# A change to a kernel

A Trainium2 kernel in Tile. Each change is traced through the code before it is run; then its result is given, and at the end why.

## The inputs

From the reference program:

~~~python
D_MODEL = 1024
BATCH = 1
SEQ = 512
DEPTH = 2
HEAD_DIM = 64
N_TOK_HEADS = 12
N_KV_HEADS = 3
GQA_GROUP = N_TOK_HEADS // N_KV_HEADS
N_MEM_HEADS = 4
N_MEM = 256
Q_W = N_TOK_HEADS * HEAD_DIM
KV_W = N_KV_HEADS * HEAD_DIM
QM_W = N_MEM_HEADS * HEAD_DIM
IN_W = Q_W + 2 * KV_W + QM_W
MIX_WIDTH = Q_W + QM_W
D_FF = -(-8 * D_MODEL // (3 * 256)) * 256
N_MIXERS = 3
BLOCK = 128
A_RADIUS = 128
C_GROUPS = ((128, 1), (512, 4), (2048, 16))
ROPE_THETA = 500000.0
ROPE_DIMS = HEAD_DIM // 4
AXIAL_THETA = 10000.0
GRID_W = 64
EPS = 1e-6
N_A = (DEPTH + 2) // N_MIXERS
N_B = (DEPTH + 1) // N_MIXERS
ATTN_SCALE = HEAD_DIM ** -0.5
kernel_name = 'hybrid_interleaved_window_axial_dilated_encoder'
_drawn_inputs = setup_inputs
def setup_inputs(seed: int = 0) -> dict:
    key = jax.random.key(seed)
    ks = jax.random.split(key, 14)
    nrm = jax.random.normal
    f32 = jnp.float32
    return {
        'x': nrm(ks[0], (BATCH, SEQ, D_MODEL), f32),
        'mem': nrm(ks[1], (BATCH, N_MEM, D_MODEL), f32),
        'mem_norm_g': 1.0 + 0.02 * nrm(ks[2], (D_MODEL,), f32),
        'w_in': nrm(ks[3], (DEPTH, D_MODEL, IN_W), f32) * D_MODEL ** -0.5,
        'w_mem_kv': nrm(ks[4], (DEPTH, D_MODEL, 2 * QM_W), f32) * D_MODEL ** -0.5,
        'w_o': nrm(ks[5], (DEPTH, MIX_WIDTH, D_MODEL), f32) * MIX_WIDTH ** -0.5,
        'g_mix_pre': 1.0 + 0.02 * nrm(ks[6], (DEPTH, D_MODEL), f32),
        'g_mix_post': 1.0 + 0.02 * nrm(ks[7], (DEPTH, D_MODEL), f32),
        'attn_sink': 0.5 * nrm(ks[8], (N_A, N_TOK_HEADS), f32),
        'qk_norm_g': 1.0 + 0.02 * nrm(ks[9], (N_B, 2, HEAD_DIM), f32),
        'w_gate_up': nrm(ks[10], (DEPTH, D_MODEL, 2 * D_FF), f32) * D_MODEL ** -0.5,
        'w_down': nrm(ks[11], (DEPTH, D_FF, D_MODEL), f32) * D_FF ** -0.5,
        'g_ffn_pre': 1.0 + 0.02 * nrm(ks[12], (DEPTH, D_MODEL), f32),
        'g_ffn_post': 1.0 + 0.02 * nrm(ks[13], (DEPTH, D_MODEL), f32),
    }
def setup_inputs(seed=0):
    import zlib
    import numpy as np
    out = dict(_drawn_inputs(seed))
    spreads = {}
    factors = {'mem_norm_g': 4.064,
     'attn_sink': 64.0,
     'qk_norm_g': 8.0,
     'g_ffn_pre': 2.764,
     'g_ffn_post': 3.769}
    for name, (base, spread) in spreads.items():
        noise = np.random.default_rng([zlib.crc32(name.encode()), seed]).standard_normal(out[name].shape)
        drawn = base * np.exp(spread * noise) if base else spread * noise
        out[name] = __import__('jax').numpy.asarray(drawn.astype(out[name].dtype))
    for name, factor in factors.items():
        out[name] = (out[name] * factor).astype(out[name].dtype)
    return out
~~~

## The kernel

This version passes the check below. Parts that the changes do not touch are left out, as marked.

~~~python
import bisect
import itertools
from contextlib import ExitStack, nullcontext
import numpy as np
import concourse.bass as bass
from concourse import mybir
F32 = mybir.dt.float32
F32R = mybir.dt.float32r
BF16 = mybir.dt.bfloat16
AF = mybir.ActivationFunctionType
OP = mybir.AluOpType
AX = mybir.AxisListType
P = 128
S = 512
NT = S // P
D = 1024
KD = D // P
DEPTH = 2
NH = 12
NG = 3
NMH = 4
HD = 64
# ... lines 23 to 29 left out
NFILL = 3
URGENT = 150
HH, HL, LH = range(3)
FIRST = ((0, 0, HH), (0, 1, HH), (0, 0, LH), (0, 1, LH), (0, 0, HL), (0, 1, HL), (1, 0, HH), (1, 1, HH), (1, 0, HL), (1, 1, HL),
         (0, 2, HH), (1, 2, HH), (0, 2, LH), (0, 3, HH), (1, 3, HH), (0, 3, LH), (1, 0, LH), (1, 1, LH), (1, 2, LH),
         (1, 3, LH), (0, 2, HL), (1, 2, HL), (0, 3, HL), (1, 3, HL))
LATE = {2: 1.2, ("r", 0): 1.05, ("r", 1): 1.3, 3: 2.2, ("r", 2): 2.4, ("r", 3): 3.4, ("m", 0): 4.5, ("m", 1): 5,
# ... lines 37 to 44 stand in the diff
    return v.transpose(1, 0, 2).reshape(P, nk * nc_)
AXIAL = np.concatenate([np.arange(0, 16), np.arange(32, 48), np.arange(16, 32), np.arange(48, 64)])
def _pack(w_in, w_mem_kv, w_o, w_gate_up, w_down):
    wkv = np.empty((DEPTH, 4, P, 768), np.float32)
    wq = np.empty((DEPTH, 4, 2, P, 1024), np.float32)
    wm = np.empty((DEPTH, 4, P, 1024), np.float32)
# ... lines 51 to 57 stand in the diff
    w_in[1, :, :qk] = w_in[1][:, cols]
    for l in range(DEPTH):
        for u in range(4):
            wkv[l, u] = _unit_layout(w_in[l], 2 * u, 2, 768, 384)
            wm[l, u] = _unit_layout(w_mem_kv[l], 2 * u, 2, 0, 512)
        for c in range(4):
            c0 = 256 * c if c < 3 else 1152
            for u in range(2):
                wq[l, c, u] = _unit_layout(w_in[l], 4 * u, 4, c0, 256)
        for h in range(2):
            for u in range(KD // 2):
                wo[l, h, u] = _unit_layout(w_o[l], 2 * u, 2, 512 * h, 512)
# ... lines 70 to 76 stand in the diff
    return dict(wkv=wkv, wq=wq, wm=wm, wo=wo, wgu=wgu, wd=wd, ws=ws)
def _columns(g):
    return np.ascontiguousarray(g.reshape(-1, KD, P).transpose(2, 0, 1).reshape(P, -1))
def _tables():
    ident = np.eye(P, dtype=np.float32)
    r = np.arange(P)[:, None]
    c = np.arange(P)[None, :]
    mask = np.zeros((P, 3 * P), np.float32)
    mask[:, :P] = np.where(c >= r, 0.0, BIG)
    mask[:, 2 * P:] = np.where(c <= r, 0.0, BIG)
    def tab(pos, n, theta):
        e = (np.arange(0, n, 2, dtype=np.float32) / np.float32(n)).astype(np.float64)
        inv = (np.float64(theta) ** -e).astype(np.float32)
        ang = (pos.astype(np.float32)[:, None] * inv[None, :]).astype(np.float64)
        return np.cos(ang).astype(np.float32), np.sin(ang).astype(np.float32)
    pos = np.arange(S)
# ... lines 93 to 95 left out
    ta = np.stack([np.concatenate([ca, ca], 1), np.concatenate([-sa, sa], 1)])
    tb = np.stack([np.concatenate([cr, cc, cr, cc], 1), np.concatenate([-sr, -sc, sr, sc], 1)])
    ta = ta.reshape(2, NT, P, 16).transpose(2, 0, 1, 3).reshape(P, -1)
    tb = tb.reshape(2, NT, P, 64).transpose(2, 0, 1, 3).reshape(P, -1)
    return dict(ident=ident, mask=mask, ropea=np.ascontiguousarray(ta), ropeb=np.ascontiguousarray(tb))
def _rows(ap, n):
    return bass.AP(tensor=ap.tensor, offset=ap.offset, ap=[[0, P], [1, n]])
def carve(pool, name, ks):
    t = pool.tile([P, 256 * sum(ks) + 64], F32R, tag=name, name=name, bufs=1)
    cut = [(FORM + 256 * sum(ks[:i]), 256 * k) for i, k in enumerate(ks)]
    v = [t[:, a:a + n].rearrange("p (k n) -> p k n", n=256) for a, n in cut]
    return [v[i:i + 2] for i in range(0, len(v), 2)]
class Forms:
    def __init__(self, trunk, keep, tmp):
        self.tr, self.nc = trunk, trunk.nc
        self.a1, self.a22 = carve(keep, "a1", [KD, KD, 4, 4])
        (self.a21,) = carve(tmp, "a21", [4, 4])
        self.as1 = tmp.tile([P, KD, 256], F32, tag="as1", name="as1", bufs=1)
        self.tmp, self.s, self.left = tmp, None, []
    def new_s(self):
        sf = [[self.tr.rows(q, z, "sf") for z in range(2)] for q in range(2)]
        self.s = {n: [sf[i // 2][z][:, :, i % 2 * 256:i % 2 * 256 + 256] for z in range(2)]
                  for i, n in enumerate(("nS1", "S2", "S3", "S4"))}
    def plain(self, z, k, q):
        return self.a1[z][:, k] if q == 0 else (self.a21, self.a22)[k // 4][z][:, k % 4]
    def form(self, name, z, k):
        if name in ("A11", "A12"):
            return self.a1[z][:, k + 4 * (name == "A12")]
        return self.a22[z][:, k] if name == "A22" else self.s[name][z][:, k]
    def turn(self, t, h):
        tr, nc = self.tr, self.nc
        q, c = t // 2, slice(t % 2 * P, t % 2 * P + P)
        if q and self.s is None:
            self.new_s()
        for b in range(2):
# ... lines 131 to 138 left out
            dst = (self.a21, self.a22)[b]
# ... lines 140 to 147 left out
    def finish(self, z):
        tr, v = self.tr, self.nc.vector
        with tr.tc.issue_after(self.last[0]), tr.tc.issue_after(self.last[1]):
            for c, a21, a22 in self.left[z:z + 1]:
                s1, s2, s3, s4 = [self.temp(f"s{i}") for i in (1, 2, 3, 4)]
                v.tensor_sub(s1, a22, a21)
                v.scalar_tensor_tensor(s2, s1, -1.0, self.as1[:, :4, c], op0=OP.mult, op1=OP.subtract)
                v.tensor_sub(s3, self.as1[:, :4, c], a21)
                v.scalar_tensor_tensor(s4, s2, -1.0, self.as1[:, 4:, c], op0=OP.mult, op1=OP.subtract)
                for n, x in (("S2", s2), ("nS1", s1), ("S3", s3), ("S4", s4)):
                    tr.split(self.s[n][0][:, :, c], self.s[n][1][:, :, c], x)
    def temp(self, tag, n=1):
        return self.tmp.tile([P, 4, P], F32, tag="t" + tag, name=tag, bufs=n)
class Trunk:
    def __init__(self, tc, a):
        self.tc, self.nc, self.a, self.nraw, self.more, self.early = tc, tc.nc, a, 0, None, {}
        self.pairs, self.todo, self.stores = {}, [], []
    def pool(self, stack, name, side="left", **kw):
        return stack.enter_context(self.tc.tile_pool(name=name, bufs=1, side=side, reuse_waits="tile", **kw))
# ... lines 167 to 174 left out
    def psum(self, stack, name):
        return stack.enter_context(self.tc.tile_pool(name=name, bufs=1, space=bass.MemoryType.PSUM,
                                                      reuse_waits="tile"))
    def ahead(self):
        if self.stores:
            for dst, src in self.stores:
                self.nc.sync.dma_start(dst, src)
            self.stores = []
        elif self.todo:
            name, *at = self.todo.pop(0)
            pair = self.unit(self.a[name][tuple(at)])
            self.pairs[(name, *at)] = [self.dram.tile([P, 1024], F32, name="pair", tag="_".join(map(str, (name, z, *at))))
                                       for z in range(2)]
            self.stores = [(self.pairs[(name, *at)][z], pair[z].bitcast(F32)) for z in range(2)]
    def unit(self, src, side=0, pool=None, parts=1, put=None, x=0, dst=None, key=None, g=None, raw=None, pair=None, early=None):
        nc, n = self.nc, src.shape[-1]
        own = raw or self.early.pop(early, None)
        if pair in self.pairs:
            def fetch():
                dst[key] = [self.whl.tile([P, 1024], F32R, tag=z, name=f"w{z}", bufs=4) for z in ("hi", "lo")]
                for z in range(2):
                    nc.sync.dma_start(dst[key][z].bitcast(F32), self.pairs[pair][z])
            put(x, fetch)
            return
        def load():
            raw = own or self.raw()
            hi, lo = [(pool or self.whl).tile([P, 1024], F32R, tag=z, name=f"w{z}", bufs=4) for z in ("hi", "lo")]
            if not own:
                nc.sync.dma_start(raw[:, :n], src)
            return raw, hi, lo
        def part(t, c0, c1):
            raw, hi, lo = t
            if g is None:
                self.split(hi[:, c0:c1], lo[:, c0:c1], raw[:, c0:c1], side)
                return
            m = n // g.shape[1]
            for k in range(c0 // m, c1 // m):
                c = slice(k * m, k * m + m)
                if side & 1:
                    nc.gpsimd.tensor_scalar(raw[:, c], raw[:, c], g[:, k:k + 1], 1.0, op0=OP.mult, op1=OP.mult)
                else:
                    self.split_scaled(hi[:, c], lo[:, c], raw[:, c], g[:, k:k + 1], side)
            if side & 1:
                self.split(hi[:, c0:c1], lo[:, c0:c1], raw[:, c0:c1], side)
        if put is None:
            t = load()
            for z in range(parts):
                part(t, z * n // parts, (z + 1) * n // parts)
            return t[1:]
        box = []
        def first():
            box.append(load())
            dst[key] = box[0][1:]
            part(box[0], 0, n // NPART)
        put(x, first)
        for z in range(1, NPART):
            put(x + z / 4, lambda z=z: part(box[0], z * n // NPART, (z + 1) * n // NPART))
    def raw(self):
# ... lines 233 to 235 left out
        return self.wraw.tile([P, 1024], F32, tag="raw", name="raw", bufs=3)
    def side(self, l, key, u):
        return PACE[l][key][u]
    def mm3(self, out, lh, ll, rh, rl, first, last):
        mm = self.nc.tensor.matmul
        mm(out, lh, rh, start=first, stop=False)
        mm(out, lh, rl, start=False, stop=False)
        mm(out, ll, rh, start=False, stop=last)
    def split(self, hi, lo, src, pool=0):
        nc = self.nc
        if pool & 2:
            a = nc.gpsimd.tensor_scalar(hi, src, 1.0, 1.0, op0=OP.mult, op1=OP.mult)
        else:
            a = nc.scalar.activation(hi, src, AF.Copy)
        if pool & 1:
            b = nc.gpsimd.tensor_tensor(lo, src, hi.bitcast(F32), op=OP.subtract)
        else:
            b = nc.vector.tensor_sub(lo, src, hi.bitcast(F32))
        return a.ins, b.ins
    def urgent(self):
        return self.tc.high_priority(URGENT)
    def split_scaled(self, hi, lo, src, r, pool=0):
# ... lines 258 to 262 left out
        nc.vector.scalar_tensor_tensor(lo, src, r, hi.bitcast(F32), op0=OP.mult, op1=OP.subtract)
# ... lines 264 to 318 left out
        w, ps = {}, []
# ... lines 320 to 360 left out
    def rope_a(self, x, t, n):
        v = self.nc.vector
        tmp = self.core.tile([P, 4, 16], F32, tag="rt", name="rt", bufs=2)
# ... lines 364 to 368 left out
    def rope_b(self, x, t, n, z):
        nc = self.nc
        v = nc.vector
        sq = self.core.tile([P, 4, HD], F32, tag="rt", name="sq", bufs=2)
# ... lines 373 to 377 left out
        tmp = self.core.tile([P, 4, HD], F32, tag="rt", name="rt", bufs=2)
        gc, gs = self.gt[:, z, 0, t], self.gt[:, z, 1, t]
# ... lines 380 to 384 left out
    def rope(self, l, x, t, n, z):
        return self.rope_b(x, t, n, z) if l else self.rope_a(x, t, n)
    def kv_pieces(self, l):
# ... lines 388 to 392 left out
        def prod(t, st, u, which=None):
# ... lines 394 to 406 left out
            if u == 3 and which in (None, HL):
# ... lines 408 to 411 left out
                ins = nc.scalar.activation(kx[:, :NG], kv[:, 0], AF.Copy, scale=r).ins
# ... lines 413 to 424 left out
        for t in range(NT):
            st = {}
            steps = [z[1:] for z in FIRST if z[0] == t] if l == 0 and t < 2 else [(u,) for u in range(4)]
# ... lines 428 to 441 left out
                st["ps"] = self.ps.tile([P, 512], F32, tag="acc", name="ps", bufs=2)
# ... lines 443 to 477 left out
    def score(self, hd, i):
# ... lines 479 to 493 left out
        src = s
        if sink is not None:
# ... lines 496 to 499 left out
            src = p
# ... lines 501 to 507 left out
    def score_mem(self, hd, i):
# ... lines 509 to 520 left out
        nc.vector.tensor_reduce(nm[:, i:i + 2], s, axis=AX.X, op=OP.min)
        for z in range(2):
# ... lines 523 to 525 left out
            hd["p"].append(p)
        if i == 2:
            self.normalise(hd)
    def normalise(self, hd):
# ... lines 530 to 536 left out
        for z, (k0, k1) in enumerate(hd["rng"]):
            n = (k1 - k0) * P
            self.pooled = nc.gpsimd.tensor_scalar(hd["p"][z][:, :n], hd["p"][z][:, :n], rd[:, z:z + 1], 1.0,
                                                  op0=OP.mult, op1=OP.mult)
    def turn(self, hd, j):
# ... lines 542 to 545 left out
        for z, i in enumerate(qs):
# ... lines 547 to 550 left out
        self.split(th[:, :m], tl[:, :m], tp[:, :m])
        hd[j] = (qs[0] * P, (qs[-1] + 1) * P, th[:, :m].rearrange("p a b -> p (a b)"),
                 tl[:, :m].rearrange("p a b -> p (a b)"))
    def value(self, hd, j):
        nc = self.nc
        if j == 0:
            hd["o"] = self.ps.tile([P, S], F32, tag="pv", name="o", bufs=1)
        o, hg = hd["o"], hd["hg"]
        c0, c1, th, tl = hd[j]
        last = j == hd["nk"] - 1
        nc.tensor.matmul(o[:, c0:c1], hd["v"](j), th, start=(j == 0), stop=False, skip_group_check=True)
        nc.tensor.matmul(o[:, c0:c1], hd["v"](j), tl, start=False, stop=last, skip_group_check=True)
        if not last:
            return
        odd = hg % 2
        here = slice(HD, P) if odd else slice(0, HD)
        there = slice(0, HD) if odd else slice(HD, P)
# ... lines 568 to 586 stand in the diff
        if l == 0:
            self.mask = self.core.tile([P, 3 * P], F32, name="mask", tag="mask")
            self.loads()
            nc.sync.dma_start(self.mask, self.a["mask"])
        self.pbufs = (3 * P, 15) if l == 0 else (4 * P, 12)
        qT, mk, items, count = {}, {}, [], itertools.count()
        def put(x, f):
            bisect.insort(items, (x, next(count), f), key=lambda z: (-z[0], -z[1]))
        def lay(tiles, x0, dx, lag, due, at=None):
            for t, (prods, last, *mid) in enumerate(tiles):
                for u, f in enumerate(prods):
                    put(x0 + (t + u / len(prods) if at is None or t >= len(at) else at[t][u]) * dx, f)
                for f in mid:
                    put(min(x0 + (t + 1) * dx + 0.15, due(t) - 0.002), f)
                put(min(x0 + (t + 1) * dx + lag, due(t) - 0.001), last)
# ... lines 602 to 610 left out
        def heads():
            for hg in range(NH + NMH):
                c, h = divmod(hg, 4)
                hd = dict(hg=hg, q=lambda c=c, h=h: qT[c][:, h], sink=hg if l == 0 and c < 3 else None)
# ... lines 615 to 626 left out
                for j in range(hd["nk"]):
                    x = x0 + (pc["lag"] + j * pc["jstep"] if c < 3 else pc["hlag"] + j * pc["hjstep"])
                    put(x, lambda hd=hd, j=j: self.turn(hd, j))
                    put(x + pc["vlag" if c < 3 else "hvlag"], lambda hd=hd, j=j: self.value(hd, j))
        if l == 0:
            put(-0.5, lambda: nc.gpsimd.tensor_scalar(self.nsink, self.sink, -1.0, 1.0, op0=OP.mult, op1=OP.mult))
# ... lines 633 to 636 left out
        for z, key in enumerate(list(late)):
            at = pc["late"] + z - (len(late) - 1) if l else LATE[key]
# ... lines 639 to 660 left out
    def post_norm(self, t, og, y, e, ss, gn, resid, dst, rs, h=None):
# ... lines 662 to 688 left out
    def heads_out(self, l, put, xw, xs, x0, dx):
        self.nbank = 0
        self.wo, self.po, self.th = {}, [], {}
        for u in range(4):
            self.unit(self.a["wo"][l, 0, u], self.side(l, "owm", u), put=put, x=xw[u], dst=self.wo, key=u,
                      pair=("wo", l, 0, u))
        def part(k):
# ... lines 696 to 698 left out
            self.split(self.th[k // 4][0][:, k % 4], self.th[k // 4][1][:, k % 4], self.tok[:, k],
                       self.side(l, "tw", k))
        def prod(k, t):
            if t == len(self.po):
                self.po.append(self.bank())
                if t == 2:
                    self.held = self.turns.pop()
# ... lines 706 to 713 left out
    def mix_out(self, l, forms, resid, dst):
        a, nc = self.a, self.nc
        g, gn = self.gain(a["g_mix_post"][l], "gpost"), self.gain(a["g_ffn_pre"][l], "gpre")
        po = self.po + [self.bank() for _ in range(NT - NFILL)]
        self.turns.insert(1, self.held)
        w1 = []
        for u in range(4):
# ... lines 721 to 723 left out
            w1.append(self.unit(a["wo"][l, 1, u], parts=WPART, side=self.side(l, "owm", 4 + u)))
        ss, e, y = [], [], []
        for t in range(NT):
            ss.append(self.small.tile([P, 2], F32, tag="ss2", name="ss2", bufs=4))
            y.append(self.npool.tile([P, D], F32, tag=f"y{t}", name="y", bufs=1))
            self.mean_square(po[t], ss[t][:, 0:1], self.junk())
            e.append(self.first_half(ss[t][:, 0:1]))
            nc.vector.tensor_mul(y[t][:, :512], po[t], g[:, :512])
        late = {}
        for t in range(NT):
            ps = self.bank()
            for k in range(KD):
                if t == NT - 1 and k == KD // 2:
                    late.pop(1)()
                self.prod(ps, self.heads, KD, k, t, w1[k // 2])
            if t == 2:
                late.pop(0)()
            self.mean_square(ps, ss[t][:, 1:2], self.junk())
            nc.vector.tensor_mul(y[t][:, 512:], ps, g[:, 512:])
            h = self.npool.tile([P, D], F32, tag="h", name="h", bufs=2)
            self.post_norm(t, [y[t][:, 512 * z:512 * z + 512] for z in range(2)], y[t], e[t], ss[t][:, 1:2], gn, resid,
# ... lines 745 to 765 stand in the diff
            c = slice(z * 512, z * 512 + 512)
            self.mm3(ps, get(0, k, t), get(1, k, t), wu[0][:, c], wu[1][:, c], k == 0, k == len(fs) - 1)
    def tagged(self, tag, name="ps"):
        if tag == "s":
            self.turns.append(self.turns.pop(0))
            return self.ps.tile([P, 512], F32, tag=self.turns[-1], name=name, bufs=1)
        return self.ps.tile([P, 512], F32, tag=tag, name=name, bufs={"acc": 2, "pv": 1, "t": 2}[tag])
    def ffn_out(self, get, w, fs, o, head, gpost, gpre, resid, dst, rs):
# ... lines 774 to 777 left out
        nu = len(fs) // 2
        def join(ps, t, h):
            c = slice(512 * h, 512 * h + 512)
            nc.vector.tensor_add(o[t][:, c], o[t][:, c], ps)
            self.mean_square(o[t][:, c], ss[:, t, h:h + 1], self.junk())
            if h == 0:
                e.append(self.first_half(ss[:, t, 0:1]))
            nc.vector.tensor_mul(o[t][:, c], o[t][:, c], g[:, c])
        def ending(t):
            og = self.npool.tile([P, 512], F32, tag="og", name="og", bufs=1)
            s2 = self.small.tile([P, 2], F32, tag="ss2", name="ss2", bufs=4)
            for z in range(2):
                ps = self.tagged(("acc", "s")[z])[:, :256]
                for u in range(nu):
                    for k in (2 * u, 2 * u + 1):
                        c = slice((k % 2) * 512 + 256 * z, (k % 2) * 512 + 256 * z + 256)
                        self.mm3(ps, get(0, k, t), get(1, k, t), wu[u][0][:, c], wu[u][1][:, c], k == 0, k == len(fs) - 1)
                c = slice(512 + 256 * z, 768 + 256 * z)
                nc.vector.tensor_add(o[t][:, c], o[t][:, c], ps)
                self.mean_square(o[t][:, c], s2[:, z:z + 1], self.junk()[:, :256])
                if z == 0:
                    nc.gpsimd.tensor_tensor(e[t], e[t], s2[:, :1], op=OP.add)
                nc.vector.tensor_mul(og[:, 256 * z:256 * z + 256], o[t][:, c], g[:, c])
            return og, s2[:, 1:2]
        e, ps = [], head["ps"]
        for u in range(nu):
# ... lines 804 to 810 stand in the diff
        if rs is not None:
            self.new_hT()
        late = {}
        for t in range(NT):
            if rs is None and t == NT - 1:
                og, last = ending(t)
                self.post_norm(t, [o[t][:, :512], og], o[t], e[t], last, gn, resid, dst, rs)
                break
            ps = self.tagged(("s", "pv", "acc", "acc")[t])
            for u in range(nu):
                self.down_prod(ps, get, fs, u, t, wu[u])
            if rs is not None and t >= 2:
                late.pop(t - 2)()
            if rs is not None and t == NT - 1:
                self.wkv = [self.unit(self.a["wkv"][1, u]) for u in range(4)]
            join(ps, t, 1)
            late[t] = self.post_norm(t, [o[t][:, 512 * z:512 * z + 512] for z in range(2)], o[t], e[t], ss[:, t, 1:2],
                                     gn, resid, dst, rs)
# ... lines 829 to 831 left out
    def ffn(self, l, pools, forms, late, done):
        nc = self.nc
        f32r = lambda pool, shape, tag, n=1: pool.tile(shape, F32R, tag=tag, name=tag, bufs=n)
        F, o, gu, tmp = {}, [], pools["gu"], None
        w, raw, st, turn, kept, forms_due, ends = {}, {}, {}, {}, {}, [], {}
        def units(f):
            w[f] = [self.unit(self.a["wgu"][l, f, b]) for b in range(2)]
        def plain(f, b, q, pg):
            c = slice(256 * q, 256 * q + 256)
            for k in range(KD):
                s = slice(k * P, (k + 1) * P)
                self.mm3(pg[b][:, c], w[f][b][0][:, s], w[f][b][1][:, s], forms.plain(0, k, q), forms.plain(1, k, q),
                         k == 0, k == KD - 1)
        def hidden(i, n=S):
            return [f32r(pools["f"], [P, n], f"f{z}{i}") for z in range(2)]
        def signed(pair, c, src):
            nc.scalar.activation(pair[0][:, c], src, AF.Copy, scale=-1.0)
            return nc.vector.scalar_tensor_tensor(pair[1][:, c], src, -1.0, pair[0][:, c].bitcast(F32), op0=OP.mult,
                                                  op1=OP.subtract).ins
# ... lines 851 to 857 stand in the diff
            def low():
                nc.vector.tensor_sub(s[:, a], s[:, a], s[:, b])
                signed(p, b, s[:, a])
                kept[i] = s
            def high():
                q = i - HALF
                r, x = kept.pop(q), temp("q")
                nc.vector.tensor_add(x[:, b], s[:, b], r[:, a])
                nc.vector.tensor_sub(x[:, a], s[:, b], r[:, b])
                F["S12", q] = v = hidden(2 * HALF + q)
                self.split(v[0], v[1], x)
                nc.vector.tensor_sub(r[:, a], s[:, a], x[:, b])
# ... lines 870 to 882 stand in the diff
        def temp(tag, n=512):
            return tmp.tile([P, n], F32, tag=tag, name=tag, bufs={"c": 2, "s": 2, "k": HALF}.get(tag, 1))
# ... lines 885 to 891 stand in the diff
            nc.vector.scalar_tensor_tensor(s, s, -1.0, pg[1], op0=OP.mult, op1=OP.mult)
            keep_hidden(f, s, f, 0)
        def pair(f, key, src, n=1024):
            hi, lo = [self.whl.tile([P, 1024], F32R, tag=z, name=f"w{z}", bufs=4) for z in ("hi", "lo")]
            self.split(hi[:, :n], lo[:, :n], src)
            st[f][key] = (hi, lo)
        def wide(tag):
# ... lines 899 to 905 stand in the diff
        def add(dst, src):
            queue(nc.gpsimd, dst, src, accum_op=OP.add, max_dma_last_dim=4096)
        def load_far(f):
            sa, sb = self.a["wgu"][l, f, 0], self.a["wgu"][l, f, 1]
            ru, rb = wide("ru"), wide("rb")
            st[f] = dict(ru=ru, rb=rb)
            queue(nc.sync, ru[:, :512], sb[:, :512])
            queue(nc.sync, rb, sb)
            add(ru[:, :512], sa[:, :512])
            add(rb[:, :512], sb[:, 512:])
        def prep_a(f):
            st.setdefault(f, {})
            src = self.a["wgu"][l, f]
            ra = self.wraw.tile([P, 1024], F32, tag="raw", name="raw", bufs=3)
            nc.sync.dma_start(ra, src[0])
            raw[f] = ra
            if not far(f):
                rb = st[f]["rb"] = wide("rb")
                nc.sync.dma_start(rb, src[1])
            pair(f, "a", ra)
        def load_b(f):
            rb = st[f]["rb"]
            ru = st[f]["ru"] if far(f) else wide("ru")
            with self.tc.issue_after(forms.last[1] if f == 3 else self.flo) if f > 2 else nullcontext():
                if not far(f):
                    nc.vector.tensor_add(ru[:, :512], raw[f][:, :512], rb[:, :512])
                    nc.vector.tensor_add(rb[:, :512], rb[:, :512], rb[:, 512:])
                nc.vector.tensor_add(ru[:, 512:], ru[:, :512], rb[:, 512:])
            st[f]["ru"] = ru
        def prep_c(f):
            ru, rb = st[f]["ru"], st[f]["rb"]
            pair(f, "c", ru)
        def prep_b(f):
            pair(f, "b", st[f]["rb"])
        def prep_d(f):
            nc.vector.tensor_add(raw[f][:, 512:], raw[f][:, 512:], st[f]["ru"][:, 512:])
            pair(f, "d", raw[f][:, 512:], 512)
        def seven(f, out, key, z, form, start):
            wh, wl = st[f][key]
            for k in range(4):
                s = slice((4 * z + k) * P, (4 * z + k + 1) * P)
                mm = nc.tensor.matmul
                rh, rl = forms.form(form, 0, k), forms.form(form, 1, k)
# ... lines 949 to 951 left out
        def copy(f, tag, src):
            st[f][tag] = temp(tag, 256)
            nc.scalar.activation(st[f][tag], src, AF.Copy)
        def p1(f):
            st[f]["x"] = self.tagged("s")[:, :256]
            seven(f, st[f]["x"], "a", 0, "A11", True)
# ... lines 958 to 964 left out
        def body(f, pos, nxt, nxt2, nxt3, lot, fill, begin):
            d = st[f]
            x = d["x"]
            seven(f, x, "c", 1, "S2", False)
# ... lines 969 to 972 left out
            if nxt is not None:
                load_b(nxt)
                prep_c(nxt)
                p1(nxt)
            else:
                fill[0]()
            seven(f, x, "b", 1 - 1, "S3", False)
            c = d["cc"] = temp("c")
            nc.vector.tensor_add(c[:, 256:], x, d["p5"])
            if nxt is not None:
                p2(nxt)
            else:
                fill[1]()
            if nxt2 is not None:
                prep_a(nxt2)
            if nxt3 is not None and far(nxt3):
                load_far(nxt3)
            begin(nxt, nxt2)
            seven(f, y, "b", 1, "S4", False)
            nc.vector.tensor_add(c[:, :256], y, d["u2"])
            if nxt is not None:
                prep_b(nxt)
            due()
            seven(f, x, "d", 0, "A22", False)
# ... lines 997 to 999 left out
            keep_hidden(f, s, pos, lot)
            if nxt is not None:
                prep_d(nxt)
            st.pop(f)
        pgs = []
        for f in range(2):
            units(f)
            pgs.append([self.bank() for _ in range(2)])
            for b in range(2):
                plain(f, b, 0, pgs[f])
                if f == 0 and b == 1:
                    late.pop(2)()
                if f == 1 and b == 0:
                    late.pop(3)()
        pools["norm"].close()
        ff = pools["ff"]
        pools["f"] = self.pool(ff, f"f{l}")
        op = self.pool(ff, f"o{l}")
        o = [op.tile([P, D], F32, tag=f"o{t}", name="o", bufs=1) for t in range(NT)]
# ... lines 1019 to 1029 stand in the diff
        def load_block(main, *src, rs=None):
            t = [main, rs or tmp.tile([P, 512], F32, tag="rs", name="rs", bufs=4)]
            for z, x in enumerate(t):
                for n, y in enumerate(src):
                    y = y[z] if isinstance(y, list) else y[:, 1024 * z:1024 * z + x.shape[-1]]
                    if n == 0:
                        queue(nc.sync, x, y)
                    else:
                        add(x, y)
            return t
        def pairs(t):
            out = []
            for x in t:
                n = x.shape[-1]
                hi, lo = [self.whl.tile([P, 1024], F32R, tag=z, name=f"w{z}", bufs=4) for z in ("hi", "lo")]
# ... lines 1045 to 1054 stand in the diff
                mm(ps[t], ll, rh, start=False, stop=i == HALF - 1, skip_group_check=True)
        BY_ROW = [(i, t) for t in range(2) for i in range(HALF)]
        BY_UNIT = [(0, 0), (1, 0), (0, 1), (1, 1), (2, 0), (2, 1)]
        def out_of(ps, row, col, less=False):
            for t in range(2):
# ... lines 1060 to 1066 stand in the diff
                h["b21"] = load_block(wide("rb"), b21)
            elif step == 1:
                h["t2"] = load_block(wide("ru"), b22, h["t1"])
            elif step == 2:
                h["t3"] = load_block(wide("rb"), b12, b22)
            else:
                m, rs = wide("rb"), tmp.tile([P, 512], F32, tag="rs", name="rs", bufs=4)
                h["t4"] = load_block(wide("rb"), b21, h["t2"])
                h["b22"] = load_block(m, b22, rs=rs)
        def down_begin(h):
# ... lines 1077 to 1113 stand in the diff
            prep_a(gs[1])
            if far(gs[2]):
                load_far(gs[2])
            p1(gs[0])
# ... lines 1118 to 1151 stand in the diff
    def start(self, mkp):
        nc, a = self.nc, self.a
        late = {}
        with ExitStack() as st:
            tmp = self.pool(st, "memtmp", side="right")
            rs, self.rm = self.new_rs(), self.new_rs()
            self.new_hT()
            ident, gcol = self.ident, self.gcol
            nc.scalar.dma_start(gcol, a["gcol"])
            zero = tmp.tile([P, 512], BF16, tag="zero", name="zero", bufs=1)
            nc.vector.memset(zero, 0.0)
            busy = lambda n: [nc.tensor.matmul(idle, zero[:, :P], zero, start=True, stop=True) for _ in range(n)]
# ... lines 1164 to 1166 left out
            xT = [turned("xT") for _ in range(2)]
            raw = [tmp.tile([P, 768], F32, tag="wkv", name="raw", bufs=4) for _ in range(4)]
            nc.scalar.dma_start(raw[0], a["wkv"][0, 0])
            nc.sync.dma_start(xT[0][:, :4], a["xT"][0, 0])
            nc.sync.dma_start(raw[1], a["wkv"][0, 1])
# ... lines 1172 to 1174 left out
            for u in range(2, 4):
                nc.sync.dma_start(raw[u], a["wkv"][0, u])
            nc.sync.dma_start(self.cst, a["cst"])
            self.scale_rows(rs, by_row=True)
            def parts(t, qs=range(2)):
                c = slice(t * P, t * P + P)
# ... lines 1181 to 1183 left out
            def mem_parts(m):
                c = slice(m * P, m * P + P)
# ... lines 1186 to 1190 left out
            for u in range(4):
                self.wkv.append(self.unit(a["wkv"][0, u], side=self.side(0, "kw", u), raw=raw[u], parts=1 if u > 1 else 2))
# ... lines 1193 to 1195 left out
            nc.scalar.activation(self.identr, ident, AF.Copy)
        rows, mT, mh, last = {}, [], [], []
        def queued(dst, src):
            with self.tc.issue_after(last[-1]) if last else nullcontext():
                last.append(nc.sync.dma_start(dst, src).ins)
# ... lines 1201 to 1204 left out
        def turn(t):
# ... lines 1206 to 1211 left out
        def raw(name, u, src):
# ... lines 1213 to 1226 left out
        def mem_rows():
            for m in range(2):
                mh.append(mkp.tile([P, D], F32, tag=("kma", "kmb")[m], name="mh", bufs=1))
# ... lines 1230 to 1235 left out
        scr = lambda: self.core.tile([P, S], F32, tag="tmp", name="scr", bufs=2)
# ... lines 1237 to 1246 left out
    def run(self):
        tc, nc, a = self.tc, self.nc, self.a
        with ExitStack() as top:
# ... lines 1250 to 1255 left out
            dram = self.dram = top.enter_context(tc.tile_pool(name="dram", bufs=1, space=bass.MemoryType.DRAM))
# ... lines 1257 to 1265 left out
            self.gt = glob.tile([P, 2, 2, NT, HD], F32, name="gt")
# ... lines 1267 to 1275 left out
            for l in range(DEPTH):
                last = l == DEPTH - 1
# ... lines 1278 to 1294 left out
                forms = Forms(self, self.pool(keep, f"keep{l}", side="right"),
# ... lines 1296 to 1304 left out
                get, fs, o, head = self.ffn(l, pools, forms, late, keep.close)
# ... lines 1306 to 1319 left out
def kernel(x, mem, mem_norm_g, w_in, w_mem_kv, w_o, g_mix_pre, g_mix_post, attn_sink,
# ... lines 1321 to 1325 left out
    ins = dict(x=x, mem=mem, mem_norm_g=mem_norm_g, g_mix_pre=g_mix_pre, g_mix_post=g_mix_post,
               attn_sink=attn_sink, qk_norm_g=qk_norm_g, g_ffn_pre=g_ffn_pre, g_ffn_post=g_ffn_post)
    ins = {k: arr(v) for k, v in ins.items()}
# ... lines 1329 to 1346 left out
~~~

## The check

Each version is built for the chip and then run in the instruction-level simulator with its race detector on. The run must end, and the outputs must be finite and agree with the reference within bounds. A version can fail by a data race, a semaphore race, a deadlock, NaN or inf, wrong values, a read of memory that it has not written, or a refusal by the build. The simulator fills memory that was never written with NaN and refuses most reads of bytes that still belong to an earlier tile. Tile gives a tile its slot at its first write; tiles of one tag take their slots in the order in which the code first writes them, while other ready work may be reordered; a deadlock over slots is found when the kernel is built.

## Change 1, to the kernel above

~~~diff
--- before.py
+++ after.py
@@ -37,8 +37,8 @@
         "rows": 4, ("rm", 0): 6, ("rm", 1): 6.2}
 FORM = 12
 PLACE = (128, dict(hT=22, th=0, sf=28)), (48, dict(hT=6, th=48, sf=FORM))
-LOTS = ((0, 8), (8, 14), (14, 22))
-SEVEN, HALF = 1, 3
+LOTS = ((0, 2), (2, 8), (8, 14), (14, 22))
+SEVEN, HALF = (1, 2), 3
 PACE = [{'lag': 1.692, 'vlag': 0.479, 'jstep': 0.213, 'kstep': 0.375, 'klag': 0.742, 'qoff': [0.212, 0.126, 0.099], 'qlag': 1.02, 'late': 0.6, 'moff': -0.235, 'mdur': 0.562, 'mlag': 0.697, 'kw': [0, 0, 0, 0], 'mw': [2, 1, 1, 0], 'qw': [0, 0, 0, 1, 3, 3, 3, 3], 'hoff': 0, 'ow': [10.3, 10.8, 12.2, 13.2], 'ox': 11.4, 'od': 0.3, 'hstep': 0.872, 'hlag': 1.742, 'hjstep': 0.135, 'hvlag': 0.751, 'owm': [0, 0, 0, 0, 0, 0, 0, 0], 'q0step': 0.27, 'q0off': -0.032, 'q0lag': 0.919, 'm0off': -0.078, 'm0dur': 0.002, 'm0lead': 1.887, 'mlead': 1.201, 'qlead': 0.921, 'q0lead': 1.555, 'qstep': 1.002, 'tw': [0, 0, 0, 0, 0, 0, 0, 0], 'h2off': 0}, {'lag': 1.824, 'vlag': 0.535, 'jstep': 0.218, 'kstep': 0.777, 'klag': 1.715, 'qoff': [-0.027, -0.162, -0.027], 'qlag': 1.189, 'late': 2.15, 'moff': -0.088, 'mdur': 0.384, 'mlag': 1.205, 'kw': [0, 0, 0, 0], 'mw': [0, 0, 0, 0], 'qw': [0, 0, 0, 0, 0, 3, 1, 1], 'hoff': 0, 'ow': [10.2, 10.7, 12.2, 13.2], 'ox': 11.3, 'od': 0.3, 'hstep': 0.946, 'hlag': 1.847, 'hjstep': 0.295, 'hvlag': 0.568, 'owm': [0, 0, 0, 0, 0, 0, 0, 0], 'q0step': 0.718, 'q0off': -0.018, 'q0lag': 1.136, 'm0off': -1.059, 'm0dur': 0.171, 'm0lead': 2.465, 'mlead': 3.162, 'qlead': 1.895, 'q0lead': 1.42, 'qstep': 0.998, 'tw': [0, 0, 0, 0, 0, 0, 0, 0], 'h2off': 0.016}]
 def _unit_layout(w, k0, nk, c0, nc_):
     v = w[k0 * P:(k0 + nk) * P, c0:c0 + nc_].reshape(nk, P, nc_)
@@ -51,7 +51,7 @@
     wo = np.empty((DEPTH, 2, KD // 2, P, 1024), np.float32)
     wgu = np.empty((DEPTH, NF, 2, P, 1024), np.float32)
     wd = np.empty((DEPTH, 2, NF // 2, P, 1024), np.float32)
-    ws = np.empty((DEPTH, 2, 2, P, HALF * 512), np.float32)
+    ws = np.empty((DEPTH, len(SEVEN), 2, 2, P, HALF * 512), np.float32)
     qk = NH * HD + NG * HD
     cols = (np.arange(0, qk, HD)[:, None] + AXIAL[None, :]).reshape(-1)
     w_in = w_in.copy()
@@ -70,7 +70,8 @@
             for u in range(NF // 2):
                 wd[l, h, u] = _unit_layout(w_down[l], 2 * u, 2, 512 * h, 512)
             for z in range(2):
-                ws[l, z, h] = _unit_layout(w_down[l], LOTS[SEVEN][0] + HALF * z, HALF, 512 * h, 512)
+                for n, c in enumerate(SEVEN):
+                    ws[l, n, z, h] = _unit_layout(w_down[l], LOTS[c][0] + HALF * z, HALF, 512 * h, 512)
         for f in range(NF):
             for b in range(2):
                 wgu[l, f, b] = _unit_layout(w_gate_up[l], 0, KD, b * DFF + f * P, P)
@@ -568,19 +569,23 @@
         tmp = self.core.tile([P, S], F32, tag="tmp", name="tmp", bufs=2)
         nc.scalar.activation(tmp[here], o[there], AF.Copy)
         nc.vector.tensor_add(self.tok[here, hg // 2], o[here], tmp[here])
-    def axial(self, buf):
+    def axial(self, buf, queue, ends):
         nc, a = self.nc, self.a
         rt = buf[:, :2 * NT * HD].rearrange("p (a t d) -> p a t d", a=2, d=HD)
         g = buf[:, 2 * NT * HD:2 * NT * HD + 2 * HD].rearrange("p (z d) -> p z d", d=HD)
-        nc.sync.dma_start(buf[:, :2 * NT * HD], a["ropeb"])
-        nc.sync.dma_start(buf[:, 2 * NT * HD:2 * NT * HD + 2 * HD], _rows(a["qk_norm_g"], 2 * HD))
-        nc.gpsimd.tensor_scalar(g[:, 0], g[:, 0], -(HD ** -0.5), 1.0, op0=OP.mult, op1=OP.mult)
+        queue(nc.sync, buf[:, :2 * NT * HD], a["ropeb"])
+        queue(nc.sync, buf[:, 2 * NT * HD:2 * NT * HD + 2 * HD], _rows(a["qk_norm_g"], 2 * HD))
+        with self.tc.issue_after(ends[nc.gpsimd]):
+            last = nc.gpsimd.tensor_scalar(g[:, 0], g[:, 0], -(HD ** -0.5), 1.0, op0=OP.mult, op1=OP.mult).ins
         for z in range(2):
-            nc.gpsimd.tensor_mul(self.gt[:, z, 0], rt[:, 0], g[:, z, None, :].to_broadcast([P, NT, HD]))
+            with self.tc.issue_after(last):
+                last = nc.gpsimd.tensor_mul(self.gt[:, z, 0], rt[:, 0], g[:, z, None, :].to_broadcast([P, NT, HD])).ins
             for h in range(2):
                 o, i = slice(32 * h, 32 * h + 32), slice(32 - 32 * h, 64 - 32 * h)
-                nc.gpsimd.tensor_mul(self.gt[:, z, 1, :, o], rt[:, 1, :, o],
-                                     g[:, z, None, i].to_broadcast([P, NT, 32]))
+                with self.tc.issue_after(last):
+                    last = nc.gpsimd.tensor_mul(self.gt[:, z, 1, :, o], rt[:, 1, :, o],
+                                                g[:, z, None, i].to_broadcast([P, NT, 32])).ins
+        ends[nc.gpsimd] = last
     def mixer(self, l, mkp, late, tokp):
         nc = self.nc
         pc = PACE[l]
@@ -745,21 +750,6 @@
                            dst, None, h)
             late[t] = lambda t=t, h=h: forms.turn(t, h)
         return late
-    def down(self, get, w, fs, c, o, head=None):
-        nc = self.nc
-        for h in range(2):
-            ps = head["ps"] if h == 0 else [self.tagged(z) for z in ("s", "pv", "acc", "acc")]
-            for u in range(len(fs) // 2):
-                wu = head["w"] if (h, u) == (0, 0) else self.unit(w[h, fs[0] // 2 + u])
-                for t in range(0 if h or u else 2, NT):
-                    self.down_prod(ps[t], get, fs, u, t, wu)
-                self.ahead()
-            for t in range(NT):
-                z = o[t][:, 512 * h:512 * h + 512]
-                if c == 0:
-                    nc.scalar.activation(z, ps[t], AF.Copy)
-                else:
-                    nc.vector.tensor_add(z, z, ps[t])
     def down_prod(self, ps, get, fs, u, t, wu):
         for z in range(2):
             k = 2 * u + z
@@ -804,7 +794,8 @@
             wu = head["w"] if u == 0 else self.unit(w[0, fs[0] // 2 + u])
             for t in range(0 if u else 2, NT):
                 self.down_prod(ps[t], get, fs, u, t, wu)
-            self.ahead()
+                if t % 2:
+                    self.ahead()
         for t in range(NT):
             join(ps[t], t, 0)
         wu = [self.unit(w[1, fs[0] // 2 + u]) for u in range(nu)]
@@ -851,7 +842,7 @@
         def keep_hidden(f, s, i, lot):
             p = F[f] = hidden(i)
             a, b = slice(0, 256), slice(256, 512)
-            if lot != SEVEN or i >= HALF:
+            if lot not in SEVEN or i >= HALF:
                 self.flo = signed(p, slice(0, 512), s)
             else:
                 self.flo = signed(p, a, s[:, a])
@@ -870,13 +861,13 @@
                 if q % 2 == 0:
                     F["S4", q // 2] = hidden(3 * HALF + q // 2, 512 if q < HALF - 1 else 256)
                 signed(F["S4", q // 2], (a, b)[q % 2], r[:, a])
-            if lot == SEVEN:
+            if lot in SEVEN:
                 forms_due.append(low if i < HALF else high)
         def due():
             while forms_due:
                 forms_due.pop(0)()
-        def block(name, z, i, t):
-            f0 = LOTS[SEVEN][0]
+        def block(lot, name, z, i, t):
+            f0 = LOTS[lot][0]
             key, h = {"A11": (f0 + i, 0), "S3": (f0 + i, 1), "A12": (f0 + HALF + i, 0), "A22": (f0 + HALF + i, 1),
                       "S1": (("S12", i), 0), "S2": (("S12", i), 1), "S4": (("S4", i // 2), i % 2)}[name]
             return F[key][z][:, 256 * h + P * t:256 * h + P * t + P]
@@ -885,7 +876,7 @@
         def product(f):
             if f < 2:
                 return o[2 + f][:, :512]
-            return temp("k" if 0 <= f - LOTS[SEVEN][0] < HALF else "s")
+            return temp("k" if any(0 <= f - LOTS[c][0] < HALF for c in SEVEN) else "s")
         def act(f, pg):
             s = product(f)
             nc.scalar.activation(s, pg[0], AF.Silu)
@@ -899,7 +890,7 @@
             n = turn[tag] = turn.get(tag, -1) + 1
             return (gx if n % 3 == 2 else gu).tile([P, 1024], F32, tag=tag, name=tag, bufs=1 if n % 3 == 2 else 2)
         def far(f):
-            return 1 < f - LOTS[SEVEN][0] < 2 * HALF
+            return any(1 < f - LOTS[c][0] < 2 * HALF for c in SEVEN)
         def queue(eng, *args, **kw):
             with self.tc.issue_after(ends[eng]) if eng in ends else nullcontext():
                 ends[eng] = eng.dma_start(*args, **kw).ins
@@ -1019,11 +1010,24 @@
         for f in range(2):
             for b in range(2):
                 plain(f, b, 1, pgs[f])
+            if f == 1:
+                raw0 = wide("ru")
+                nc.sync.dma_start(raw0, self.a["wd"][l][0, 0])
+                w0 = [self.unit(self.a["wd"][l][0, 0], raw=raw0), self.unit(self.a["wd"][l][1, 0])]
             act(f, pgs[f])
             if f == 0:
                 forms.finish(0)
                 prep_a(2)
                 forms.finish(1)
+        get = lambda z, k, t: F[k][z][:, t * P:(t + 1) * P]
+        for h, tags in enumerate(("t t acc acc", "pv s s acc")):
+            ps = [self.tagged(z) for z in tags.split()]
+            for k in range(2):
+                c = slice(512 * k, 512 * k + 512)
+                for t in range(NT):
+                    self.mm3(ps[t], get(0, k, t), get(1, k, t), w0[h][0][:, c], w0[h][1][:, c], k == 0, k == 1)
+            for t in range(NT):
+                nc.scalar.activation(o[t][:, 512 * h:512 * h + 512], ps[t], AF.Copy)
         pools["forms"].close()
         extra = ExitStack()
         tmp, gx = self.pool(extra, f"ft{l}"), self.pool(extra, f"gx{l}")
@@ -1045,10 +1049,10 @@
                 self.split(hi[:, :n], lo[:, :n], x)
                 out.append((hi, lo))
             return out
-        def times(ps, name, pr, steps, fresh):
+        def times(ps, h, name, pr, steps, fresh):
             mm = nc.tensor.matmul
             for i, t in steps:
-                lh, ll = block(name, 0, i, t), block(name, 1, i, t)
+                lh, ll = block(h["lot"], name, 0, i, t), block(h["lot"], name, 1, i, t)
                 rh, rl = [pr[i // 2][z][:, i % 2 * 512:i % 2 * 512 + 512] for z in range(2)]
                 mm(ps[t], lh, rh, start=fresh and i == 0, stop=False, skip_group_check=True)
                 mm(ps[t], lh, rl, start=False, stop=False, skip_group_check=True)
@@ -1060,7 +1064,7 @@
                 z = o[2 * row + t][:, 512 * col:512 * col + 512]
                 (nc.vector.tensor_sub if less else nc.vector.tensor_add)(z, z, ps[t])
         def down_load(h, step):
-            (b11, b12), (b21, b22) = [[self.a["ws"][l, z, n] for n in range(2)] for z in range(2)]
+            (b11, b12), (b21, b22) = [[self.a["ws"][l, SEVEN.index(h["lot"]), z, n] for n in range(2)] for z in range(2)]
             if step == 0:
                 h["b11"] = load_block(self.wraw.tile([P, 1024], F32, tag="raw", name="raw", bufs=3), b11)
                 h["t1"] = load_block(wide("ru"), b11, b12)
@@ -1077,37 +1081,58 @@
             h["x"] = [self.tagged("acc"), self.tagged("acc")]
             h["w"] = pairs(h["b11"])
             down_load(h, 2)
-            times(h["x"], "A11", h["w"], BY_UNIT[:4], True)
+            times(h["x"], h, "A11", h["w"], BY_UNIT[:4], True)
+        def spare():
+            if l == 0 and "rope" not in turn:
+                turn["rope"] = 1
+                self.axial(tmp.tile([P, 10 * HD], F32, tag="rope", name="rope", bufs=1), queue, ends)
+            if self.stores:
+                for dst, src in self.stores:
+                    queue(nc.sync, dst, src)
+                self.stores = []
+            elif self.todo:
+                name, *at = self.todo.pop(0)
+                x = self.wraw.tile([P, 1024], F32, tag="raw", name="raw", bufs=3)
+                queue(nc.sync, x, self.a[name][tuple(at)])
+                self.pairs[(name, *at)] = y = [self.dram.tile([P, 1024], F32, name="pair", tag="_".join(map(str, (name, z, *at))))
+                                               for z in range(2)]
+                for z in range(2):
+                    c = slice(512 * z, 512 * z + 512)
+                    hi, lo = temp("c"), temp("s")
+                    self.split(hi.bitcast(F32R), lo.bitcast(F32R), x[:, c])
+                    self.stores += [(y[0][:, c], hi), (y[1][:, c], lo)]
         def down(h):
             x = h["x"]
             due()
             out_of(x, 0, 0)
             w = pairs(h["b21"])
             z = [self.tagged("s"), self.tagged("s")]
-            times(z, "A12", w, BY_UNIT, True)
+            times(z, h, "A12", w, BY_UNIT, True)
             down_load(h, 3)
+            spare()
             out_of(z, 0, 0)
             w = pairs(h["t2"])
-            times(x, "S2", w, BY_UNIT, False)
+            times(x, h, "S2", w, BY_UNIT, False)
             out_of(x, 0, 1, True)
             w = pairs(h["t1"])
             y = [self.tagged("pv"), self.tagged("t")]
-            times(y, "S1", w, BY_ROW, True)
+            times(y, h, "S1", w, BY_ROW, True)
+            spare()
             out_of(y, 1, 1)
             w = pairs(h["t3"])
-            times(x, "S3", w, BY_ROW, False)
+            times(x, h, "S3", w, BY_ROW, False)
             out_of(x, 1, 1, True)
             w = pairs(h["b22"])
-            times(y, "S4", w, BY_ROW, False)
+            times(y, h, "S4", w, BY_ROW, False)
             out_of(y, 0, 1)
             w = pairs(h["t4"])
-            times(x, "A22", w, BY_ROW, False)
+            times(x, h, "A22", w, BY_ROW, False)
             out_of(x, 1, 0)
-        for c, (f0, f1) in enumerate(LOTS):
+        for c, (f0, f1) in list(enumerate(LOTS))[1:]:
             fs = list(range(f0, f1))
             get = lambda z, k, t, f0=f0: F[f0 + k][z][:, t * P:(t + 1) * P]
-            gs = [f for f in fs if f >= 2]
-            if c:
+            gs = fs
+            if c > 1:
                 prep_a(gs[0])
             load_b(gs[0])
             prep_c(gs[0])
@@ -1118,34 +1143,30 @@
             p2(gs[0])
             prep_b(gs[0])
             prep_d(gs[0])
-            head = {}
+            head = dict(lot=c)
             def begin(nxt, nxt2):
-                if c == SEVEN and nxt == fs[-1]:
+                if c in SEVEN and nxt == fs[-1]:
                     down_load(head, 1)
-                if c == SEVEN and nxt2 == fs[-1]:
+                if c in SEVEN and nxt2 == fs[-1]:
                     down_load(head, 0)
             def first():
-                if c == SEVEN:
+                if c in SEVEN:
                     down_begin(head)
                     return
                 head["w"] = self.unit(self.a["wd"][l][0, f0 // 2])
                 head["ps"] = [self.tagged("acc"), self.tagged("acc")]
                 self.down_prod(head["ps"][0], get, fs, 0, 0, head["w"])
             def second():
-                if c == SEVEN:
-                    times(head["x"], "A11", head["w"], BY_UNIT[4:], True)
+                if c in SEVEN:
+                    times(head["x"], head, "A11", head["w"], BY_UNIT[4:], True)
                     return
                 self.down_prod(head["ps"][1], get, fs, 0, 1, head["w"])
                 head["ps"] += [self.tagged("s"), self.tagged("s")]
             for i, f in enumerate(gs):
                 more = gs[i + 1:] + [None] * 3
                 body(f, f - f0, *more[:3], c, [first, second], begin)
-            if c == SEVEN:
+            if c in SEVEN:
                 down(head)
-            elif c < len(LOTS) - 1:
-                self.down(get, self.a["wd"][l], fs, c, o, head)
-                if l == c == 0:
-                    self.axial(wide("ru"))
         done()
         extra.close()
         return get, fs, o, head
~~~

### Trace

1. The diff, hunk by hunk.
- `LOTS` gains (0, 2); `SEVEN` becomes (1, 2), naming lots 2..7 and 8..13.
- `ws` gains an axis of length 2, filled for both lots.
- `axial` takes `queue` and `ends`, and chains its Pool instructions.
- `Trunk.down` goes, and with it its `ahead()` calls and its `Copy` into `o`.
- `ffn_out` calls `ahead()` after odd `t`.
- `keep_hidden`, `product` and `far` now test against both lots of `SEVEN`; `block` now takes a lot, and `times` and `down_load` read it from `h["lot"]`.
- A new block multiplies units 0 and 1 by `w0`, using PSUM tags t, acc, pv, s, and writes `o`.
- `spare` is new: `raw`, `c`, `s` and `rope` tiles plus DRAM pairs. The lot loop starts at 1.

2. Packing. `ws[l, n, z, h]` takes row units `LOTS[c][0] + HALF * z`: n=0 gives 2 and 5, n=1 gives 8 and 11. The reader uses `[l, SEVEN.index(h["lot"]), z, n]`, with n as column half. The axes agree, and four integers leave [P, 1536]. `load_block` reads columns 0..1023 and 1024..1535, all of it. The lines that declare the device input are left out.

3. Is `wide("ru")` legal before `gx` is assigned? `turn["ru"]` is unset, so n=0 and `(gx if n % 3 == 2 else gu)` evaluates `gu` only. The earlier `prep_a(2)` takes `rb` n=0: `far(2)` tests 1<0, false. Neither call touches the unassigned name.

4. `raw0` is filled by its own DMA, then passed as `raw=raw0`; `own` is set, so `load` skips a second DMA and `part` splits 1024 columns. `w0[1]` fetches through `self.raw()`. Each returns (hi, lo). Written before read.

5. Weight slots, tags hi and lo, four each. Writes in order: w[0] twice, w[1] twice, a2, w0[0], w0[1], c2, a3. When a3 is wanted, a2 and c2 are still held. The two `w0` pairs are released by matmuls written earlier, so a slot comes free without waiting for unit 2's `p1`. Later writes b2 and d2 follow `p2(gs[0])`. No wait points forward.

6. PSUM in the new block. h=0 takes t, t, acc, acc; h=1 takes pv, s, s, acc. The third acc tile needs a release from h=0, given by the `Copy` loop that ends the h=0 trip. `pgs` banks are released by `act(0)` and `act(1)`, both earlier. Each tile is a full 512-column bank with one group, start at k=0 and stop at k=1, so no other group's written bits are cleared. The ScalarE reads and TensorE writes share a bank only within one tile or where a later tile takes its slot, and Tile orders both.

7. Does the `Copy` into `o[2]` destroy something live? `product(0)` is `o[2][:, :512]` and `product(1)` is `o[3][:, :512]`. `keep_hidden(f, s, f, 0)` reads them at once, and lot 0 is not in `SEVEN`, so no `low` or `high` remains. The copies follow in program order, and the write-after-read is tracked. The block writes all eight halves of `o`, so every later `tensor_add(z, z, ...)` finds an initialised sum.

8. Hidden slots. F[0] and F[1] use positions 0 and 1; unit 2 is now position 0 and waits for the block's matmuls, written earlier. Lot 1: positions 0..5, `S12` in 6, 7, 8, `S4` in 9 and 10. Lot 2 rewrites them after `down` of lot 1. The last lot uses 0..7. Tags `f010` and `f10` differ. No collision appears.

9. The seven products on lot 1. `product` gives `k` to units 2, 3, 4 (three slots) and `s` to 5, 6, 7. `high` for unit 5 pops `kept[0]`; unit 7's runs in the `due()` opening `down`. Lot 2 repeats with 8, 9, 10. In `block`, lot 1 yields A11 = (2+i, 0) and A12 = (5+i, 0), matching `ws` halves at 2 and 5. `far` is true for 4..7 and 10..13; `load_far(4)` comes before `prep_a(4)` and fills `st[4]`. For unit 8, 6 < 6 is false, so it loads plainly. The last lot is never far: 14 - 8 = 6.

10. Wide slots. `raw0` shifts the `ru` count by one. Still tile n needs tile n-3 gone, or a sooner release in `gu`; `raw0` goes before unit 2's later loads. In `down_load(h, 3)`, the `rb` tiles m and t4 follow `pairs(h["b21"])`. The phase shift adds no forward wait.

11. `spare`, first call in a `down` of layer 0: `stores` is empty, so it loads `x` into a raw slot and, for z=0,1, splits 512 columns into one `c` and one `s`. Two slots of each exist; the body's last users and `high` were written before. Shapes are [P, 512] on each side, and the pair's halves z=0,1 cover 1024 columns. The second call queues the four stores, so every `down` of layer 0 ends with none pending. `fetch` later reads whole 1024-column tiles, both halves stored. The F32R view is written by `activation` and `tensor_sub`, the same rounding as `unit`.

12. Count of `ahead` work. Before: lot 0 gave 8 calls and `ffn_out` 4, enough for 6 items. Now: two items through `spare`, then u=0 gives one call and u=1..3 give two each, 7 calls, which finish 3 items. Total 5. Would a sixth be loaded with its stores never queued before use? The line that fills `todo` is left out, as are the last lines of `ffn_out`. With at most 5 items nothing is missing; the old 4 calls would have finished only 4, so the odd-`t` rule fits a list of five. This stays open as a risk.

13. `axial`. The tile is 10 * 64 = 640 columns: 512 table plus 128 gains. The DMAs go through `queue`; the Pool instructions depend on them through the tile. Is `ends[nc.gpsimd]` present? `down_load` has already called `add`, so yes. Could the sync and Pool chains form a cycle? Each edge goes from an earlier to a later instruction, and the rope DMA waits on none of the later accumulating DMAs. Pool reading what another core wrote does not arise: operands stay on their own partitions. `self.gt` is complete before layer 1's `rope_b`. The tag adds 2560 bytes per partition in layer 0 only; the total cannot be formed from the printed lines.

14. Last lot: `head = dict(lot=3)`, unit `f0 // 2` = 7, `nu` = 4. `ffn_out` gets `o` with lots 0..2 summed and adds the rest. Coverage is 0..1, 2..7, 8..13, 14..21: every hidden unit once.

15. Weighing. No printed line yields a fault. The riskiest new access is the later `fetch` of pairs made in `spare`, closed by `self.stores += [(y[0][:, c], hi), (y[1][:, c], lo)]` flushed on the second call. Remaining doubt is the length of `todo`, which could give an unwritten read, and the 2560 bytes of space. The forecast is a pass.

Verdict before the run: it passes the check (chance of passing: 77 in 100).

### Result

The version deadlocked.

~~~text
DeadlockException: Deadlock detected!
Tile xt_6951 (needed by I-6952, InstDMACopy from kernel.py::669) is waiting for a slot of tag 'x' of pool 'norm' (bufs=2); all of that tag's slots are held by xt_6841, xt_6889.
Tile whi_6807 (needed by I-6810, InstActivation from kernel.py::250) is waiting for a slot of tag 'hi' of pool 'whl' (bufs=4); all of that tag's slots are held by whi_6757, whi_6789, whi_6795, whi_6801.
Tile raw_7021 (needed by I-7024, InstDMACopy from kernel.py::204) is waiting for a slot of tag 'raw' (without tag= or offset=, a tile's tag is its name) of pool 'wraw' (bufs=3); all of that tag's slots are held by raw_6806, raw_7009, raw_7015.
If the tiles on a line above must be live at the same time, raise bufs= for their tag or give some of them another tag.
  line 1364, in kernel: with _tile.TileContext(nc) as tc:
~~~

## Trying a fix

Step 12 raised a sixth item but left it open. The message's `whi_6807` is the fourth unit of `wu` for `w[1, ...]`, after `whi_6789`, `whi_6795` and `whi_6801`. The fourth holder, `whi_6757`, lies before the joins; the id spacing fits a tile made by the last `ahead()`. `if t % 2:` gives one call at `u` 0 and two at each of `u` 1 to 3: seven, alternating load and store, so the seventh loads and leaves its pair in `self.stores`. The slot then waits for a store not yet written, `whi_6807` holds `raw_6806`, and the second half's products and `post_norm` stall (`xt_6951`, `raw_7021`). A repair must supply an even count, with each store before the `w[1, ...]` units. A second call at `u` 0 does that and completes the sixth item.

~~~diff
--- before.py
+++ after.py
@@ -795,5 +795,5 @@
             for t in range(0 if u else 2, NT):
                 self.down_prod(ps[t], get, fs, u, t, wu)
-                if t % 2:
+                if u == 0 or t % 2:
                     self.ahead()
         for t in range(NT):
~~~

At `u` 0 the trips `t` 2 and 3 now load and store, and every later `u` does so at `t` 1 and 3. Eight calls finish four items, six with the two from `spare`, and no pair stays held when `w[1, ...]` is fetched. In this loop at most two of the four `hi` slots are needed at once. What remains is a fault the deadlock hid: the F32 tiles written as F32R in `spare`, or the left-out length of `todo`. Chance of passing: 77 in 100.

The patched version passed the check.

The run confirms that the eighth call ends the deadlock; the patched version was not run on a chip. The patch cures the fault for the check and gives up no part of the change. "must supply an even count" is too strong: issuing `self.stores` by itself before `wu = [self.unit(w[1, ...` would serve after seven calls too. The message's `raw_7021` belongs neither to the second half's products nor to `post_norm`: its id and its two newer holders fit the third unit of `self.wkv`, which waits behind those products. The length of `todo` rests on a left-out line. If `whi_6757` is the seventh call's tile, as the patch bears out, the list held at least six items; no run shows its exact length.

## Why change 1 failed

A slot is freed only after its tile's last use, and the tiles of one tag are first written in code order. Ready work written later may still be moved ahead, but when the last use of every holder must itself wait for work behind a claim on the full tag, no slot can come free. The rule comes from the message and the check's description. Where the leftover pair's stores are issued is inferred: the next printed place is `spare` in layer 1, whose `queue` chains them behind that layer's other DMAs, and the last lines of `ffn_out` are left out. Before the change, one `self.ahead()` per unit made four calls in `ffn_out`, load and store in turn, ending on stores.

On a chip. The build stops while the instructions are being ordered, so no program exists and nothing reaches a chip.

The trace in hindsight. Step 12 went wrong. It counted "7 calls, which finish 3 items", which already says that a fourth load may be left over, then asked only whether a DRAM pair might lack data. It even called the odd-`t` rule a fit for a list of five, a length never established. Not asked was what the leftover pair holds: `pair = self.unit(...)` takes one of four `hi` slots until its stores are issued, and a few lines later `wu` asks for all four at once and reads them through t = 3. Running the calls by hand, load, store, load, store, load, store, load, beside `bufs=4` shows it.

The worry about a short count was misplaced: `if pair in self.pairs` falls back to an ordinary load for a weight never prepared. A pair that is loaded but not yet stored is already in `self.pairs` and gets no such fallback, so the step's other question, about a sixth item whose stores are never queued, was the right one to pursue.

Step 5 counted these slots only around the new `w0` block, and step 14 passed over `ffn_out` with `nu` = 4 without counting slots. Step 15 then looked for an unwritten read instead of a held slot.

To carry over. When a change alters how often a helper that alternates between loading a tile and issuing its readers is called, run the calls by hand and see what the helper still holds at the next place that needs more slots of that tag than are then free.
